# Start-up reordering in the fused trunk kernel: queues for the first loads, deferred constant loads, and later RMS statistics and bias-strip products

A Trainium2 kernel in Tile, reviewed for correctness before it was run.

## The reference

~~~python
import math
import jax, jax.numpy as jnp
from jax import lax
import numpy as np
D_MODEL = 2048
BATCH = 1
SEQ = 256
DEPTH = 1
BRANCH_WIDTH = 1024
N_BRANCH = 3
DIL_PAIRS = ((128, 1), (512, 4), (2048, 16))
N_DIL_GROUPS = 3
A_HEADS = 8
A_HEAD_DIM = 128
HY_BANDS = 16
HY_EMB_DIM = 1 + 2 * HY_BANDS
HY_FFN = 64
HY_ORDER = 2
HY_SHORT = 3
HY_TARGET = 1e-2
HY_FAST_PCT = 0.3
HY_SLOW_PCT = 1.5
C_HEADS = 8
C_QK_DIM = 64
C_V_DIM = 128
Q_BLOCK = 128
N_BUCKETS = 32
REL_MAX_DIST = 1024
N_BIAS_HEADS = N_DIL_GROUPS * A_HEADS + C_HEADS
NORM_EPS = 1e-6
NEG = -1e30
A_QKV_COLS = N_DIL_GROUPS * 3 * A_HEADS * A_HEAD_DIM
B_IN_COLS = (HY_ORDER + 1) * BRANCH_WIDTH
C_QKV_COLS = 2 * 2 * C_HEADS * C_QK_DIM + C_HEADS * C_V_DIM
MERGE_COLS = N_BRANCH * D_MODEL
COL_SIZES = (A_QKV_COLS, BRANCH_WIDTH, B_IN_COLS, BRANCH_WIDTH, C_QKV_COLS, BRANCH_WIDTH, MERGE_COLS)
IN_COLS = int(sum(COL_SIZES))
SPLITS = [int(s) for s in np.cumsum(COL_SIZES)[:-1]]
kernel_name = "hybrid_dilated_hyena_diffattn_encoder"
def rms_norm(x, g):
    xf = x.astype(jnp.float32)
    y = xf * lax.rsqrt(jnp.mean(xf * xf, axis=-1, keepdims=True) + NORM_EPS)
    return (y * g.astype(jnp.float32)).astype(x.dtype)
def t5_bucket(rel):
    nb = N_BUCKETS // 2
    max_exact = nb // 2
    ret = (rel > 0).astype(jnp.int32) * nb
    n = jnp.abs(rel)
    nf = jnp.maximum(n, 1).astype(jnp.float32)
    large = max_exact + (jnp.log(nf / max_exact) / math.log(REL_MAX_DIST / max_exact) * (nb - max_exact)).astype(jnp.int32)
    large = jnp.minimum(large, nb - 1)
    return ret + jnp.where(n < max_exact, n, large)
def dilated_group(q, k, v, bias_tab, dil, reach):
    B, S, H, hd = q.shape
    n = S // dil
    blk = reach
    nb = -(-n // blk)
    n_pad = nb * blk
    def split_res(t):
        return t.reshape(B, n, dil, H, hd).transpose(0, 2, 3, 1, 4)
    qs, ks, vs = split_res(q), split_res(k), split_res(v)
    qb = jnp.pad(qs, ((0, 0), (0, 0), (0, 0), (0, n_pad - n), (0, 0))).reshape(B, dil, H, nb, blk, hd)
    def band(t):
        tp = jnp.pad(t, ((0, 0), (0, 0), (0, 0), (blk, n_pad - n + blk), (0, 0)))
        tb = tp.reshape(B, dil, H, nb + 2, blk, hd)
        return jnp.concatenate([tb[:, :, :, :-2], tb[:, :, :, 1:-1], tb[:, :, :, 2:]], axis=4)
    kb, vb = band(ks), band(vs)
    t_idx = jnp.arange(blk)[:, None]
    u_idx = jnp.arange(3 * blk)[None, :]
    rel = u_idx - blk - t_idx
    m_k = jnp.arange(nb)[:, None, None] * blk - blk + u_idx
    valid = (jnp.abs(rel) <= reach)[None] & (m_k >= 0) & (m_k < n)
    bias = bias_tab[t5_bucket(rel * dil)].astype(jnp.float32).transpose(2, 0, 1)
    scale = 1.0 / math.sqrt(hd)
    logits = jnp.einsum('bdhnqc,bdhnkc->bdhnqk', qb, kb, preferred_element_type=jnp.float32) * scale
    logits = jnp.where(valid[None, None, None], logits + bias[None, None, :, None], NEG)
    lse = jax.nn.logsumexp(logits, axis=-1)
    p = jnp.exp(logits - lse[..., None])
    o = jnp.einsum('bdhnqk,bdhnkc->bdhnqc', p.astype(v.dtype), vb)
    o = o.reshape(B, dil, H, n_pad, hd)[:, :, :, :n].transpose(0, 3, 1, 2, 4).reshape(B, S, H, hd)
    lse = lse.reshape(B, dil, H, n_pad)[..., :n].transpose(0, 3, 1, 2).reshape(B, S, H)
    return o, lse
def diff_attention(q, k, v, lam, bias_tab):
    B, S, H, _, dq = q.shape
    nqb = S // Q_BLOCK
    qb = q.reshape(B, nqb, Q_BLOCK, H, 2, dq).transpose(1, 0, 2, 3, 4, 5)
    kpos = jnp.arange(S)
    scale = 1.0 / math.sqrt(dq)
    def one_block(args):
        qblk, bi = args
        qpos = bi * Q_BLOCK + jnp.arange(Q_BLOCK)
        bias = bias_tab[t5_bucket(kpos[None, :] - qpos[:, None])].astype(jnp.float32).transpose(2, 0, 1)
        logits = jnp.einsum('bqhcd,bkhcd->bhcqk', qblk, k, preferred_element_type=jnp.float32) * scale
        p = jax.nn.softmax(logits + bias[None, :, None], axis=-1)
        a = p[:, :, 0] - lam * p[:, :, 1]
        return jnp.einsum('bhqk,bkhd->bqhd', a.astype(v.dtype), v)
    o = lax.map(one_block, (qb, jnp.arange(nqb)))
    return o.transpose(1, 0, 2, 3, 4).reshape(B, S, H, v.shape[-1])
def short_conv(u, w):
    C = u.shape[-1]
    pad = HY_SHORT // 2
    return lax.conv_general_dilated(u, w[:, None, :].astype(u.dtype), window_strides=(1,), padding=((pad, pad),),
                                    dimension_numbers=('NWC', 'WIO', 'NWC'), feature_group_count=C)
def hyena_filters(L, w1, b1, freq, w2, b2, w3):
    f32 = jnp.float32
    t = jnp.linspace(0.0, 1.0, L, dtype=f32)[:, None]
    w = 2.0 * math.pi * jnp.arange(L, dtype=f32)[:, None] / L
    fb = jnp.linspace(1e-4, HY_BANDS - 1, HY_BANDS, dtype=f32)[None]
    z = jnp.concatenate([t, jnp.cos(fb * w), -jnp.sin(fb * w)], axis=-1)
    freq = freq.astype(f32)
    hid = jnp.sin(freq[0] * (z @ w1.astype(f32) + b1.astype(f32)))
    hid = jnp.sin(freq[1] * (hid @ w2.astype(f32) + b2.astype(f32)))
    h = (hid @ w3.astype(f32)).reshape(L, HY_ORDER, 2, BRANCH_WIDTH)
    max_decay = math.log(HY_TARGET) / HY_FAST_PCT
    min_decay = math.log(HY_TARGET) / HY_SLOW_PCT
    deltas = jnp.linspace(min_decay, max_decay, BRANCH_WIDTH, dtype=f32)
    decay = jnp.exp(-t * jnp.abs(deltas)[None])
    return h * decay[:, None, None, :]
def fft_conv(z, h):
    L = z.shape[1]
    n = 2 * L
    Z = jnp.fft.rfft(z, n=n, axis=1)
    Hf = jnp.fft.rfft(h, n=n, axis=0)
    return jnp.fft.irfft(Z * Hf[None], n=n, axis=1)[:, :L]
def bidir_long_conv(z, h_fwd, h_bwd, skip):
    zf = z.astype(jnp.float32)
    y = fft_conv(zf, h_fwd) + jnp.flip(fft_conv(jnp.flip(zf, 1), h_bwd), 1) + skip.astype(jnp.float32) * zf
    return y.astype(z.dtype)
def setup_inputs(seed: int = 0) -> dict:
    key = jax.random.key(seed)
    ks = jax.random.split(key, 20)
    f32 = jnp.float32
    nrm = lambda k, shape, s: jax.random.normal(k, shape, f32) * s
    return {
        "x": nrm(ks[0], (BATCH, SEQ, D_MODEL), 1.0),
        "norm_g": 1.0 + nrm(ks[1], (DEPTH, D_MODEL), 0.02),
        "final_g": 1.0 + nrm(ks[2], (D_MODEL,), 0.02),
        "w_in": nrm(ks[3], (DEPTH, D_MODEL, IN_COLS), D_MODEL ** -0.5),
        "merge_b": nrm(ks[4], (DEPTH, N_BRANCH, D_MODEL), 0.02),
        "rel_bias": nrm(ks[5], (N_BUCKETS, N_BIAS_HEADS), 0.2),
        "hy_conv": nrm(ks[6], (DEPTH, HY_SHORT, B_IN_COLS), HY_SHORT ** -0.5),
        "hy_w1": nrm(ks[7], (DEPTH, HY_EMB_DIM, HY_FFN), HY_EMB_DIM ** -0.5),
        "hy_b1": nrm(ks[8], (DEPTH, HY_FFN), 0.1),
        "hy_freq": 1.0 + nrm(ks[9], (DEPTH, 2, HY_FFN), 0.05),
        "hy_w2": nrm(ks[10], (DEPTH, HY_FFN, HY_FFN), HY_FFN ** -0.5),
        "hy_b2": nrm(ks[11], (DEPTH, HY_FFN), 0.1),
        "hy_w3": nrm(ks[12], (DEPTH, HY_FFN, HY_ORDER * 2 * BRANCH_WIDTH), 0.05 * HY_FFN ** -0.5),
        "hy_skip": nrm(ks[13], (DEPTH, HY_ORDER, BRANCH_WIDTH), 0.5),
        "diff_lam": nrm(ks[14], (DEPTH, 4, C_QK_DIM), 0.1),
        "diff_g": 1.0 + nrm(ks[15], (DEPTH, C_V_DIM), 0.02),
        "w_proj": nrm(ks[16], (DEPTH, N_BRANCH, BRANCH_WIDTH, D_MODEL), BRANCH_WIDTH ** -0.5),
        "w_out": nrm(ks[17], (DEPTH, D_MODEL, D_MODEL), D_MODEL ** -0.5),
    }
def reference(x, norm_g, final_g, w_in, merge_b, rel_bias, hy_conv, hy_w1, hy_b1, hy_freq, hy_w2, hy_b2, hy_w3,
              hy_skip, diff_lam, diff_g, w_proj, w_out):
    B, S, _ = x.shape
    W = BRANCH_WIDTH
    for l in range(DEPTH):
        h = rms_norm(x, norm_g[l])
        proj = h @ w_in[l]
        a_qkv, a_gate, b_in, b_gate, c_qkv, c_gate, merge = jnp.split(proj, SPLITS, axis=-1)
        a_qkv = a_qkv.reshape(B, S, N_DIL_GROUPS, 3, A_HEADS, A_HEAD_DIM)
        outs, lses = [], []
        for g, (win, dil) in enumerate(DIL_PAIRS):
            o_g, lse_g = dilated_group(a_qkv[:, :, g, 0], a_qkv[:, :, g, 1], a_qkv[:, :, g, 2],
                                       rel_bias[:, g * A_HEADS:(g + 1) * A_HEADS], dil, win // (2 * dil))
            outs.append(o_g)
            lses.append(lse_g)
        wts = jax.nn.softmax(jnp.stack(lses), axis=0)
        a_out = jnp.einsum('gbsh,gbshd->bshd', wts, jnp.stack(outs).astype(jnp.float32)).astype(x.dtype)
        a_out = a_out.reshape(B, S, W) * jax.nn.silu(a_gate)
        u = short_conv(b_in, hy_conv[l])
        v, x1, x2 = jnp.split(u, 3, axis=-1)
        filt = hyena_filters(S, hy_w1[l], hy_b1[l], hy_freq[l], hy_w2[l], hy_b2[l], hy_w3[l])
        z = v
        for o, gate in enumerate((x1, x2)):
            z = gate * bidir_long_conv(z, filt[:, o, 0], filt[:, o, 1], hy_skip[l, o])
        b_out = z * jax.nn.silu(b_gate)
        qk_w = 2 * C_HEADS * C_QK_DIM
        cq = c_qkv[..., :qk_w].reshape(B, S, C_HEADS, 2, C_QK_DIM)
        ck = c_qkv[..., qk_w:2 * qk_w].reshape(B, S, C_HEADS, 2, C_QK_DIM)
        cv = c_qkv[..., 2 * qk_w:].reshape(B, S, C_HEADS, C_V_DIM)
        lam_init = 0.8 - 0.6 * math.exp(-0.3 * l)
        dl = diff_lam[l].astype(jnp.float32)
        lam = jnp.exp(jnp.sum(dl[0] * dl[1])) - jnp.exp(jnp.sum(dl[2] * dl[3])) + lam_init
        c_o = diff_attention(cq, ck, cv, lam, rel_bias[:, N_DIL_GROUPS * A_HEADS:])
        c_o = rms_norm(c_o, diff_g[l]) * (1.0 - lam_init)
        c_out = c_o.reshape(B, S, W) * jax.nn.silu(c_gate)
        branches = jnp.stack([a_out, b_out, c_out], axis=2)
        proj_b = jnp.einsum('bsnw,nwd->bsnd', branches, w_proj[l])
        gates = jax.nn.sigmoid(merge.reshape(B, S, N_BRANCH, D_MODEL) + merge_b[l])
        y = jnp.sum(gates * proj_b, axis=2)
        x = x + y @ w_out[l]
    return rms_norm(x, final_g)
_drawn_inputs = setup_inputs
def setup_inputs(seed=0):
    import zlib
    import numpy as np
    out = dict(_drawn_inputs(seed))
    spreads = {}
    factors = {'norm_g': 4.696,
     'final_g': 7.653,
     'merge_b': 8.0,
     'hy_b1': 8.0,
     'hy_freq': 8.0,
     'hy_b2': 8.0,
     'diff_g': 64.0,
     'rel_bias': 3.768}
    for name, (base, spread) in spreads.items():
        noise = np.random.default_rng([zlib.crc32(name.encode()), seed]).standard_normal(out[name].shape)
        drawn = base * np.exp(spread * noise) if base else spread * noise
        out[name] = __import__('jax').numpy.asarray(drawn.astype(out[name].dtype))
    for name, factor in factors.items():
        out[name] = (out[name] * factor).astype(out[name].dtype)
    return out
~~~

## The kernel before

This version passed the check below.

Parts that the change does not touch are left out, as marked.

~~~python
import math
from contextlib import ExitStack
import numpy as np
import concourse.bass as bass
import concourse.tile as tile
from concourse import mybir
from concourse._compat import with_exitstack
F32 = mybir.dt.float32
F32R = mybir.dt.float32r
AF = mybir.ActivationFunctionType
OP = mybir.AluOpType
S = 256
D = 2048
KT = 16
BW = 1024
HEADS = 8
NEG = 1e30
EPS = 1e-6
PSUM = bass.MemoryType.PSUM
DRAM = bass.MemoryType.DRAM
TWO_PI = 2.0 * math.pi
MAGIC = 12582912.0
# ... lines 23 to 25 left out
PI_CLAMP = 3.1415925
# ... lines 27 to 66 left out
UNITS = _plan()
NU = len(UNITS)
NS = 4
def _stream(w_in, w_proj, w_out):
# ... lines 71 to 73 left out
    wp = w_proj.reshape(3, 8, 128, D)
    for q in range(NS):
        dst = ws[q].reshape(128, NS, 4, 128)
        for j in range(NS):
            c = UNITS[j]["c"]
            dst[:, j] = wi[4 * q:4 * q + 4, :, c:c + 128].transpose(1, 0, 2)
    for i, u in enumerate(UNITS):
        if i < NS:
            continue
        if u["lay"] == "b":
            ws[i].reshape(128, KT, 128)[:] = wi[:, :, u["c"]:u["c"] + 128].transpose(1, 0, 2)
        elif u["lay"] == "a":
            src = wi if u["src"] == "w_in" else wo
            dst = ws[i].reshape(128, u["nk"], u["n"])
# ... lines 88 to 106 left out
def _constants():
    c = {}
    m = np.arange(256) - 127
    d = np.clip(np.concatenate([2 * m - 1, 2 * m, 2 * m + 1]), -255, 255)
    oh = np.zeros((35, 768), np.float32)
    oh[_bucket(d), np.arange(768)] = -1.0
    oh[32] = np.where(np.abs(d) <= 64, 0.0, NEG)
    oh[33] = np.where(d % 4 == 0, 0.0, NEG)
    oh[34] = np.where(d % 16 == 0, 0.0, NEG)
    c["onehot"] = oh
    ind = np.zeros((3, 32), np.float32)
    for g in range(3):
        ind[g, 8 * g:8 * g + 8] = 1.0
    c["tabl"] = ind
    i = np.arange(128)[:, None].astype(np.float64)
    w = 2 * np.pi * (np.arange(128)[None] + 0.5) / 512
    mats = [np.cos(w * 2 * i), np.sin(w * 2 * i), np.cos(w * (2 * i + 1)), np.sin(w * (2 * i + 1))]
    c["dft"] = np.stack([x for x in mats], 1).astype(np.float32)
    c["idft"] = np.stack([x.T / 256.0 for x in mats], 1).astype(np.float32)
    L = S
    t = np.linspace(0.0, 1.0, L)[:, None]
    wv = 2.0 * math.pi * np.arange(L)[:, None] / L
    fb = np.linspace(1e-4, 15, 16)[None]
    z = np.concatenate([t, np.cos(fb * wv), -np.sin(fb * wv)], -1)
    c["zT"] = np.ascontiguousarray(z[_order()].T).astype(np.float32)
    deltas = np.abs(np.linspace(math.log(1e-2) / 1.5, math.log(1e-2) / 0.3, BW))[None]
    decay = np.exp(-t * deltas)[_order()]
    c["decay"] = np.ascontiguousarray(
        decay.reshape(2, 128, 4, 256).transpose(2, 1, 0, 3)).astype(np.float32)
    c["ident"] = np.eye(128, dtype=np.float32)
    return c
@with_exitstack
def trunk_kernel(ctx: ExitStack, tc: tile.TileContext, A, out, dbg=None):
    nc = tc.nc
    ctx.enter_context(tc.manual_schedule())
    base = ctx.enter_context(tc.tile_pool(name="base", bufs=1))
    psum = ctx.enter_context(tc.tile_pool(name="psum", bufs=1, space=PSUM))
    dram = ctx.enter_context(tc.tile_pool(name="dram", bufs=1, space=DRAM))
    phase = {}
    raw, hl, acc_of = {}, {}, {}
    def load(i):
        if i < NU:
            raw[i] = base.tile([128, 2048], F32, name=f"raw{i}", tag="raw", bufs=3)
            n = 2 if i < NS else 1
            for h in range(n):
                c = slice(2048 // n * h, 2048 // n * (h + 1))
                nc.sync.dma_start(raw[i][:, c], A["ws"][i][:, c])
    def split_part(i, h, c):
        if (i, h) not in hl:
            hl[i, h] = base.tile([128, 2, 1024], F32R, name=f"hl{i}_{h}", tag="hl", bufs=4)
        t = hl[i, h][:, :, c]
        src = raw[i][:, 1024 * h:1024 * h + 1024][:, c]
        nc.scalar.copy(t[:, 0], src)
        nc.vector.tensor_tensor(t[:, 1], src, t[:, 0].bitcast(F32), op=OP.subtract)
    def split_half(i, h):
        if i < NU:
            split_part(i, h, slice(0, 1024))
    def k1(name):
        return base.tile([128, 256], F32, name=name, tag="k1", bufs=8)
    def slab(name, shape, dt=F32):
        return base.tile(shape, dt, name=name, tag="slab", bufs=14)
    def k4(name, shape, dt=F32):
        return phase["ab"].tile(shape, dt, name=name, tag="k4", bufs=6)
    ab_ctx = ExitStack()
    phase["ab"] = ab_ctx.enter_context(tc.tile_pool(name="ab", bufs=1))
    ones = base.tile([128, 128], F32, name="ones")
    nc.vector.memset(ones, 1.0)
    eps = base.tile([128, 1], F32, name="eps")
    nc.vector.memset(eps, EPS)
    warm = base.tile([128, 1], F32, name="warm")
    norm_g = base.tile([128, KT], F32, name="norm_g")
    nc.sync.dma_start(norm_g, A["norm_g"])
    raw[0] = base.tile([128, 2048], F32, name="raw0", tag="raw", bufs=3)
    xt = [k4(f"xt{c}", [128, 4, 256]) for c in range(4)]
    def load_x(c, k0=0, k1=4):
        nc.sync.dma_start(xt[c][:, k0:k1], A["xT"][:, 4 * c + k0:4 * c + k1, :])
    for j in range(2):
        load_x(0, 2 * j, 2 * j + 2)
        c = slice(512 * j, 512 * j + 512)
        nc.sync.dma_start(raw[0][:, c], A["ws"][0][:, c])
    nc.sync.dma_start(raw[0][:, 1024:2048], A["ws"][0][:, 1024:2048])
    for i in (1, 2):
        load_x(i)
        load(i)
    load_x(3)
    nc.scalar.activation(warm, eps, AF.Sqrt)
    def const(name, shape, eng=None, tag=None):
        if tag:
            t = base.tile(shape, F32, name=name, tag="k1", bufs=8)
        else:
            t = base.tile(shape, F32, name=name)
        (eng or nc.gpsimd).dma_start(t, A[name])
        return t
    ident = const("ident", [128, 128])
    oh = slab("oh", [35, 768])
    nc.gpsimd.dma_start(oh, A["onehot"])
    tabl = const("tabl", [35, 32])
    wps = psum.tile([128, 128], F32, name="wps", tag="pa")
    for j in range(16):
        nc.tensor.matmul(wps, ones, ones, start=j == 0, stop=j == 15)
    ps_strip = psum.tile([32, 2, 512], F32, name="ps_strip", tag="pb")
    def strip_products():
        for j in range(2):
            nc.tensor.matmul(ps_strip[:, j, 0:384], tabl, oh[:, 384 * j:384 * j + 384],
                             start=True, stop=True)
    w1 = const("w1", [33, 128], tag="k1")
    zT = const("zT", [33, 256], tag="k1")
    fparam = const("fparam", [128, 4])
    w2 = const("w2", [64, 128], tag="k1")
    dft = slab("dft", [128, 4, 128])
    nc.gpsimd.dma_start(dft, A["dft"])
    idft = const("idft", [128, 4, 128])
    convw = const("convw", [128, 24, 3])
    merge_b = const("merge_b", [128, 48])
    diff_g = const("diff_g", [128, 1])
    convraw = []
    for j in range(2):
        t = base.tile([128, 260], F32, name=f"convraw{j}")
        nc.vector.memset(t[:, 0:1], 0.0)
        nc.vector.memset(t[:, 258:260], 0.0)
        convraw.append(t)
    xg = [slab(f"xg{j}", [128, 2, 512], F32R) for j in range(8)]
    def split_x(k):
        g = norm_g[:, k:k + 1]
        o = xg[k // 2][:, k % 2]
        x = xt[k // 4][:, k % 4]
        nc.scalar.activation(o[:, 0:256], x, AF.Copy, scale=g)
        nc.vector.scalar_tensor_tensor(o[:, 256:512], x, g, o[:, 0:256].bitcast(F32),
                                       op0=OP.mult, op1=OP.subtract)
    split_x(0)
    split_part(0, 0, slice(0, 512))
    for k in (1, 2, 3):
        split_x(k)
    split_part(0, 0, slice(512, 1024))
    split_half(0, 1)
    hT = base.tile([128, KT, 512], F32R, name="hT")
    rstd = base.tile([128, 256], F32, name="rstd")
    sq = base.tile([128, 2, 2], F32, name="sq")
    tok = {}
    def stats_load(j):
        tok[j] = k4(f"tok{j}", [128, 1024])
        nc.sync.dma_start(tok[j], A["x"][j // 2][:, 1024 * (j % 2):1024 * (j % 2) + 1024])
    def stats_square(j):
        nc.scalar.activation(tok[j], tok[j], AF.Square, accum_out=sq[:, j // 2, j % 2:j % 2 + 1])
    def stats_rstd():
        tot = base.tile([128, 2], F32, name="tot")
        nc.vector.tensor_tensor(tot, sq[:, :, 0], sq[:, :, 1], op=OP.add)
        pst = psum.tile([128, 256], F32, name="pst", tag="pa")
        for m in range(2):
            nc.tensor.transpose(pst[:, 128 * m:128 * m + 128], tot[:, m:m + 1].to_broadcast([128, 128]), ident)
        std = k1("std")
        nc.scalar.activation(std, pst, AF.Sqrt, scale=1.0 / D, bias=eps)
        nc.vector.reciprocal(rstd, std)
    def t_norm():
        t = {}
        for c in range(10):
# ... lines 263 to 269 left out
            if c < 8:
                t[c] = k4(f"hf{c}", [128, 2, 256])
                for k in range(2):
                    nc.vector.scalar_tensor_tensor(t[c][:, k], xt[c // 2][:, 2 * (c % 2) + k],
                                                   norm_g[:, 2 * c + k:2 * c + k + 1], rstd,
                                                   op0=OP.mult, op1=OP.mult)
            yield
    strips = dram.tile([32, 3, 256], F32, name="strips")
    def t_strips():
        st = k4("strip_sb", [32, 2, 384])
        nc.scalar.copy(st, ps_strip[:, :, 0:384])
        nc.gpsimd.dma_start(strips.rearrange("h s m -> h (s m)"), st.rearrange("h a m -> h (a m)"))
        yield
    hidHL = base.tile([128, 256], F32R, name="hidHL")
    dftHL = base.tile([128, 2, 4, 128], F32R, name="dftHL")
    idftHL = base.tile([128, 2, 4, 128], F32R, name="idftHL")
    def sine(ps, j, name):
        arg = k1(name + "a")
        nc.vector.tensor_scalar(arg, ps, fparam[:, 2 * j:2 * j + 1], fparam[:, 2 * j + 1:2 * j + 2],
                                op0=OP.add, op1=OP.mult)
        kk = k1(name + "k")
        nc.vector.tensor_scalar(kk, arg, 1.0 / TWO_PI, MAGIC, op0=OP.mult, op1=OP.add)
        nc.vector.tensor_scalar(kk, kk, MAGIC, None, op0=OP.subtract)
        for cst in (_C1, _C2, _C3):
            nc.vector.scalar_tensor_tensor(arg, kk, -cst, arg, op0=OP.mult, op1=OP.add)
        nc.vector.tensor_scalar(arg, arg, PI_CLAMP, -PI_CLAMP, op0=OP.min, op1=OP.max)
        yield
        o = k1(name + "s")
        nc.scalar.activation(o, arg, AF.Sin)
        return o
    def t_hidden():
        ps = psum.tile([128, 256], F32, name="ps_h1", tag="pb")
        nc.tensor.matmul(ps, w1, zT, start=True, stop=True)
        h1 = yield from sine(ps, 0, "h1")
        yield
        ps = psum.tile([128, 256], F32, name="ps_h2", tag="pb")
        nc.tensor.matmul(ps, w2, h1[0:64], start=True, stop=True)
        h2 = yield from sine(ps, 1, "h2")
        nc.scalar.copy(hidHL, h2)
        nc.vector.tensor_tensor(hidHL[64:128], h2[64:128], hidHL[64:128].bitcast(F32), op=OP.subtract)
        yield
        nc.scalar.copy(dftHL[:, 0], dft)
        nc.vector.tensor_tensor(dftHL[:, 1], dft, dftHL[:, 0].bitcast(F32), op=OP.subtract)
        nc.scalar.copy(idftHL[:, 0], idft)
        nc.vector.tensor_tensor(idftHL[:, 1], idft, idftHL[:, 0].bitcast(F32), op=OP.subtract)
        yield
    def mm3(o, lh, ll, rh, rl, start, stop):
# ... lines 317 to 325 left out
    def forward(xh, xl, zname):
        ps = psum.tile([128, 2, 2, 256], F32, name="ps_f" + zname, tag="pb")
# ... lines 328 to 331 left out
        ev = phase["ab"].tile([128, 2, 256], F32, name="ev" + zname, tag="ev", bufs=1)
# ... lines 333 to 338 left out
    G = {}
    def filt_load(qd, o):
        w3 = k4(f"w3_{qd}_{o}", [128, 2, 256])
        nc.gpsimd.dma_start(w3, A["w3"][qd, o])
        sk = k1(f"sk{qd}_{o}")
        nc.gpsimd.dma_start(sk[0:1], A["skip"][o:o + 1, 256 * qd:256 * qd + 256])
        if o == 0:
            dc = phase["ab"].tile([128, 2, 256], F32, name=f"dc{qd}", tag="dc", bufs=1)
            nc.gpsimd.dma_start(dc, A["decay"][qd])
            decay[qd] = dc
        return w3, sk
    def t_filter(qd, o):
# ... lines 351 to 360 left out
        ps = psum.tile([128, 2, 2, 256], F32, name=f"ps_ef{qd}_{o}", tag="pb")
# ... lines 362 to 374 left out
    U = {}
# ... lines 376 to 387 left out
    def t_hyena(qd):
        yield
        ps = psum.tile([128, 2, 2, 256], F32, name=f"ps_t{qd}", tag="pb")
        for s in range(2):
            for ct in range(2):
                for tt in range(2):
                    nc.tensor.transpose(ps[:, s, tt, 128 * ct:128 * ct + 128],
                                        U[qd, s, ct][:, 128 * tt:128 * tt + 128], ident)
        vh = k4(f"vh{qd}", [128, 2, 2, 256], F32R)
        nc.scalar.copy(vh[:, 0], ps[:, 0])
        nc.vector.tensor_tensor(vh[:, 1], ps[:, 0], vh[:, 0].bitcast(F32), op=OP.subtract)
        x1 = phase["ab"].tile([128, 2, 256], F32, name=f"x1_{qd}", tag="x1", bufs=1)
# ... lines 400 to 406 left out
        ps = psum.tile([128, 2, 256], F32, name=f"ps_i{qd}", tag="pb")
# ... lines 408 to 421 left out
        ps = psum.tile([128, 2, 256], F32, name=f"ps_o{qd}", tag="pb")
        for ct in range(2):
            for par in range(2):
                for f in range(2):
                    nc.tensor.matmul(ps[:, ct, 128 * par:128 * par + 128],
                                     p[:, par, f, 128 * ct:128 * ct + 128], idft[:, 2 * par + f],
                                     start=f == 0, stop=f == 1)
        b = br[1][qd // 2][:, 2 * (qd % 2):2 * (qd % 2) + 2]
        nc.vector.tensor_tensor(b, ps, b, op=OP.mult)
        yield
    QK, V = {}, {}
    toeplitz = lambda row, seg, n, rs=0: bass.AP(
        tensor=strips.tensor, offset=strips.offset + row * 768 + seg * 256,
        ap=[[1, 128], [rs or 256, n], [1, 128]])
    ABIAS = {}
    def load_abias(h):
        t = phase["ab"].tile([128, 6, 128], F32, name=f"ab{h}", tag="ab", bufs=2)
        nc.gpsimd.dma_start(t[:, 0:3], toeplitz(h, 0, 3))
        nc.gpsimd.dma_start(t[:, 3:5], toeplitz(8 + h, 1, 2, 8 * 768))
        ABIAS[h] = t
    def t_attn_a(h):
# ... lines 443 to 445 left out
        lg = psum.tile([128, 2, 512], F32, name=f"lg{h}", tag="pa")
# ... lines 447 to 451 left out
        P = k4(f"P{h}", [128, 2, 512])
        mx = base.tile([128, 2], F32, name=f"mx{h}", tag="mx", bufs=2)
        sm = base.tile([128, 2], F32, name=f"sm{h}", tag="sm", bufs=2)
# ... lines 455 to 466 left out
        rc = base.tile([128, 2], F32, name=f"rc{h}", tag="rc", bufs=2)
        nc.vector.reciprocal(rc, sm)
        for qt in range(2):
            nc.vector.tensor_scalar(P[:, qt], P[:, qt], rc[:, qt:qt + 1], None, op0=OP.mult)
        if h + 2 < HEADS:
            load_abias(h + 2)
        yield
        pt = psum.tile([128, 8, 128], F32, name=f"pt{h}", tag="pa")
        for kt in range(2):
            for qt in range(2):
                nc.tensor.transpose(pt[:, 2 * kt + qt], P[:, qt, 128 * kt:128 * kt + 128], ident)
        for g in (1, 2):
            for qt in range(2):
                nc.tensor.transpose(pt[:, 2 + 2 * g + qt], P[:, qt, 128 + 128 * g:256 + 128 * g], ident)
        PTh = k4(f"PTh{h}", [128, 2, 2, 256], F32R)
        PTg = k4(f"PTg{h}", [128, 4, 128])
# ... lines 483 to 487 left out
        av = psum.tile([128, 2, 128], F32, name=f"av{h}", tag="pa")
# ... lines 489 to 498 left out
    CBIAS = {}
    def load_cbias(h):
        t = phase["c"].tile([128, 3, 128], F32, name=f"cb{h}", tag="cb", bufs=2)
        nc.gpsimd.dma_start(t, toeplitz(24 + h, 0, 3))
        CBIAS[h] = t
    nlam = base.tile([128, 1], F32, name="nlam")
    def lam_init():
        lamp = k1("lamp").rearrange("p (a d) -> p a d", a=4)
        nc.gpsimd.dma_start(lamp, bass.AP(tensor=A["lamp"].tensor, offset=A["lamp"].offset,
                                          ap=[[0, 128], [64, 4], [1, 64]]))
        pr = k1("lam_p")
        prv = pr[:, 0:128].rearrange("p (a d) -> p a d", a=2)
        lv = lamp.rearrange("p (a b) d -> p a b d", a=2)
        nc.vector.tensor_tensor(prv, lv[:, :, 0], lv[:, :, 1], op=OP.mult)
        e = base.tile([128, 2], F32, name="lam_e")
# ... lines 514 to 517 left out
    def t_attn_c(h):
        qk, v, cb = QK["c", h], V["c", h // 4], CBIAS[h]
        v0 = 128 * (h % 4)
        lg = psum.tile([128, 2, 2, 256], F32, name=f"clg{h}", tag="pa")
# ... lines 522 to 526 left out
        P = phase["c"].tile([128, 2, 2, 256], F32, name=f"cP{h}", tag="cP", bufs=1)
        mx = base.tile([128, 4], F32, name=f"cmx{h}", tag="cmx", bufs=2)
        sm = base.tile([128, 4], F32, name=f"csm{h}", tag="csm", bufs=2)
# ... lines 530 to 538 left out
        rc = base.tile([128, 2, 2], F32, name=f"crc{h}", tag="crc", bufs=2)
        nc.vector.reciprocal(rc, sm.rearrange("p (a b) -> p a b", a=2))
        nc.vector.tensor_tensor(rc[:, :, 1], rc[:, :, 1], nlam.to_broadcast([128, 2]), op=OP.mult)
        for qt in range(2):
            nc.vector.tensor_scalar(P[:, qt, 0], P[:, qt, 0], rc[:, qt, 0:1], None, op0=OP.mult)
            nc.vector.scalar_tensor_tensor(P[:, qt, 0], P[:, qt, 1], rc[:, qt, 1:2], P[:, qt, 0],
                                           op0=OP.mult, op1=OP.add)
# ... lines 546 to 548 left out
        pt = psum.tile([128, 2, 256], F32, name=f"cpt{h}", tag="pa")
        for kt in range(2):
            for qt in range(2):
                nc.tensor.transpose(pt[:, kt, 128 * qt:128 * qt + 128],
                                    P[:, qt, 0, 128 * kt:128 * kt + 128], ident)
        PT = phase["c"].tile([128, 2, 2, 256], F32R, name=f"cPT{h}", tag="cPT", bufs=1)
        nc.scalar.copy(PT[:, 0], pt)
        nc.vector.tensor_tensor(PT[:, 1], pt, PT[:, 0].bitcast(F32), op=OP.subtract)
        yield "late"
        av = psum.tile([128, 2, 128], F32, name=f"cav{h}", tag="pa")
# ... lines 559 to 564 left out
    CO = {}
    def t_cnorm():
        co = CO["o"]
        ms = base.tile([128, 16], F32, name="ms")
        ps = psum.tile([128, 16], F32, name="ps_ms", tag="pb")
        prev = None
        for hp in range(5):
            if prev is not None:
                for j in range(4):
                    c = 4 * (hp - 1) + j
                    nc.tensor.matmul(ps[:, c:c + 1], prev[:, j // 2, 128 * (j % 2):128 * (j % 2) + 128],
                                     ones[:, 0:1], start=True, stop=True)
            if hp < 4:
                prev = phase["c"].tile([128, 2, 256], F32, name=f"csq{hp}", tag="qkc", bufs=3)
# ... lines 579 to 581 left out
        nc.vector.reciprocal(ms, ms)
        nc.vector.tensor_scalar(ms, ms, 1.0 - (0.8 - 0.6 * math.exp(0.0)), None, op0=OP.mult)
        yield
        for j in range(2):
            pb = psum.tile([128, 8, 128], F32, name=f"ps_bc{j}", tag="pb")
            for c in range(8):
                cc = 8 * j + c
                nc.tensor.transpose(pb[:, c], ms[:, cc:cc + 1].to_broadcast([128, 128]), ident)
            b = br[2][j].rearrange("p h i -> p (h i)")
            cj = co[:, 4 * j:4 * j + 4].rearrange("p h i -> p (h i)")
            nc.vector.scalar_tensor_tensor(b, cj, diff_g, b, op0=OP.mult, op1=OP.mult)
            nc.vector.tensor_tensor(b, pb.rearrange("p c i -> p (c i)"), b, op=OP.mult)
            yield
    BHL = {}
# ... lines 596 to 605 left out
    def slab2(name, shape, dt=F32):
        return phase["n"].tile(shape, dt, name=name, tag="slab2", bufs=6)
# ... lines 608 to 614 left out
    def new_acc(i, j=0):
        t = psum.tile([128, 512], F32, name=f"acc{i}_{j}", tag="acc", bufs=4)
        return t
    def mm_unit(i, h, ms=(0, 1)):
        u = UNITS[i]
        t = hl[i, h]
        if i < NS:
            for j in (2 * h, 2 * h + 1):
                if i == 0:
                    acc_of[j] = new_acc(j)
                acc = acc_of[j]
                for k in range(4):
# ... lines 627 to 629 left out
                    nc.tensor.matmul(acc[:, 0:256], t[:, 1, c], m[:, 0:256],
                                     start=False, stop=i == NS - 1 and k == 3)
        elif u["lay"] in "bp":
            if u["lay"] == "p":
                acc = acc_of[i, h] = new_acc(i, h)
# ... lines 635 to 640 left out
            for j, kt in enumerate(ks):
                if u["lay"] == "p":
                    m = BHL[u["n"]][kt // 2][:, kt % 2]
                elif i < i_conv:
                    m = xg[kt // 2][:, kt % 2]
                else:
# ... lines 647 to 649 left out
                nc.tensor.matmul(acc[:, 0:256], t[:, 1, 128 * j:128 * j + 128], m[:, 0:256],
                                 start=False, stop=last and j == 7)
        else:
            n, nk = u["n"], u["nk"]
            if u["t"] == 0 and h == 0 and 0 in ms:
                acc_a["cur"] = [new_acc(i, m) for m in range(2)]
            acc = acc_a["cur"]
            for j in range(nk // 2):
                kt = u["t"] * nk + h * (nk // 2) + j
                src = yHL[kt // 2][:, kt % 2] if u["kind"] == "out" else hT[:, kt]
                wh, wl = t[:, 0, n * j:n * j + n], t[:, 1, n * j:n * j + n]
                for m in ms:
                    xh, xl = src[:, 128 * m:128 * m + 128], src[:, 256 + 128 * m:384 + 128 * m]
                    o = acc[m][:, 0:n]
                    nc.tensor.matmul(o, xh, wh, start=kt == 0, stop=False)
                    nc.tensor.matmul(o, xh, wl, start=False, stop=False)
                    nc.tensor.matmul(o, xl, wh, start=False, stop=kt == KT - 1)
            acc_of[i] = acc
    def half_b(acc, nm, scale=1.0):
        t = base.tile([128, 256], F32, name="eb" + nm, tag="eb", bufs=2)
        if scale == 1.0:
            nc.scalar.copy(t, acc[:, 256:512])
        else:
            nc.scalar.mul(t, acc[:, 256:512], scale)
        return t
    def summed(acc, nm, dst, scale=1.0):
        eb = half_b(acc, nm, scale)
        if scale == 1.0:
            nc.vector.tensor_tensor(dst, acc[:, 0:256], eb, op=OP.add)
        else:
            nc.vector.scalar_tensor_tensor(dst, acc[:, 0:256], scale, eb, op0=OP.mult, op1=OP.add)
    tasks = {"a": [], "b": []}
    queued = []
    place = {"a": None, "b": None}
    def ev_gate(i, u):
        if u["i"] % 4 == 0:
            br[u["br"]].append(slab(f"br{u['br']}_{u['i']}", [128, 4, 256]))
        d = br[u["br"]][u["i"] // 4][:, u["i"] % 4]
        summed(acc_of[i], f"{i}", d)
        if i < i_conv:
            nc.vector.tensor_tensor(d, d, rstd, op=OP.mult)
        yield
        nc.scalar.activation(d, d, AF.Silu)
    def ev_conv(i, u):
        eb = half_b(acc_of[i], f"{i}")
        cr = convraw[i % 2]
        ct = u["s"] * 8 + u["qd"] * 2 + u["ct"]
        v129 = cr[:, 1:259].rearrange("p (a b) -> p a b", a=2)[:, ::-1, 0:128]
        v130 = cr.rearrange("p (a b) -> p a b", a=2)
        p2 = lambda x: x.rearrange("p (a b) -> p a b", a=2)
        nc.vector.tensor_tensor(v129, p2(acc_of[i][:, 0:256]), p2(eb), op=OP.add)
        yield
        uu = k1(f"u{i}")
        nc.scalar.activation(p2(uu), v129, AF.Copy, scale=convw[:, ct, 1:2])
        yield
        nc.vector.scalar_tensor_tensor(p2(uu), v130[:, :, 0:128], convw[:, ct, 0:1], p2(uu),
                                       op0=OP.mult, op1=OP.add)
        nc.vector.scalar_tensor_tensor(p2(uu), v130[:, :, 1:129], convw[:, ct, 2:3], p2(uu),
                                       op0=OP.mult, op1=OP.add)
        U[u["qd"], u["s"], u["ct"]] = uu
        if u["s"] == 2:
            b = br[1][u["qd"] // 2][:, 2 * (u["qd"] % 2) + u["ct"]]
            nc.vector.tensor_tensor(b, uu, b, op=OP.mult)
        if u["s"] == 1 and u["ct"] == 1:
            tasks["b"].append(t_hyena(u["qd"]))
            if u["qd"] < 3:
                tasks["b"].append(t_filter(u["qd"] + 1, 0))
    def ev_av(i, u):
        if not u["last"]:
            return
        acc = acc_of[i]
        if u["off"] == 0:
            V["a", u["pair"]] = v1, v2 = (slab(f"va{u['pair']}", [128, 2, 2, 256], F32R),
                                          slab(f"vb{u['pair']}", [128, 2, 2, 256]))
            for m in range(2):
                nc.scalar.copy(v1[:, m, 0], acc[m][:, 0:256])
                nc.scalar.copy(v2[:, m, 0], acc[m][:, 256:512])
            yield
            for m in range(2):
# ... lines 729 to 734 left out
    def ev_aqk(i, u):
# ... lines 736 to 738 left out
        qk, qk2 = QK["a", h]
        d = k1(f"qk{i}") if g == 0 else qk2[:, 2 * g - 2 + sd]
        if sd == 0:
            put_q(i, d, -1.0 / math.sqrt(128))
# ... lines 743 to 766 left out
    def ev_cqk(i, u):
        h = u["h"]
        t = k1(f"cqk{i}")
        lo, hi = slice(0, 64), slice(64, 128)
        if u["s"] == 0:
            qk = QK["c", h] = phase["c"].tile([128, 6, 256], F32R, name=f"qkc{h}", tag="qkc", bufs=3)
# ... lines 773 to 795 left out
    def ev_merge(i, u):
        sg[u["n"], u["d"]] = k1(f"mg{i}")
        summed(acc_of[i], f"{i}", sg[u["n"], u["d"]])
        yield
        if u["n"]:
            sigmoid(u["n"], u["d"])
    def sigmoid(n, d):
        nc.scalar.activation(sg[n, d], sg[n, d], AF.Sigmoid, bias=merge_b[:, 16 * n + d:16 * n + d + 1])
    def ev_proj(i, u):
        n = u["n"]
# ... lines 806 to 810 left out
        for j in range(2):
            d = 2 * u["dp"] + j
            yd = y[d // 4][:, d % 4]
            t = k1(f"pj{i}_{j}")
            summed(acc_of[i, j], f"{i}_{j}", t)
            if n == 0:
# ... lines 817 to 823 left out
                o = yHL[d // 2][:, d % 2]
                nc.scalar.copy(o[:, 0:256], yd)
                nc.vector.tensor_tensor(o[:, 256:512], yd, o[:, 0:256].bitcast(F32), op=OP.subtract)
            yield
    def add_out(i, ch, m):
        c = 512 * (ch % 2)
        x = xres[m][ch // 2][:, c:c + 512]
        nc.vector.tensor_tensor(x, acc_of[i][m], x, op=OP.add)
        nc.scalar.activation(fin["sq"], x, AF.Square, accum_out=fin["ss"][m][:, ch:ch + 1])
        nc.vector.tensor_tensor(x, x, fin["g"][ch // 2][:, c:c + 512], op=OP.mult)
    def ev_out(i, u):
        if not u["last"]:
            return
        for m in range(2):
            add_out(i, u["ch"], m)
            yield
    EV = dict(gate=ev_gate, conv=ev_conv, av=ev_av, aqk=ev_aqk, cv=ev_cv, cqk=ev_cqk,
              merge=ev_merge, proj=ev_proj, out=ev_out)
    def step(q):
        while tasks[q]:
            try:
                place[q] = next(tasks[q][0])
                return
            except StopIteration:
                tasks[q].pop(0)
        place[q] = None
    def drain(q):
        while tasks[q]:
            step(q)
    tasks["b"] += [t_strips(), t_norm(), t_hidden(), t_filter(0, 0)]
    first = {}
    for i, u in enumerate(UNITS):
        first.setdefault((u["kind"], u.get("br"), u.get("n") if u["kind"] in ("merge",) else None), i)
    i_conv = first["conv", None, None]
    i_cgate = first["gate", 2, None]
    i_c = first["cv", None, None]
    i_n = [first["merge", None, n] for n in range(3)]
    i_out = first["out", None, None]
    c_ctx, n_ctx = ExitStack(), ExitStack()
    for i in range(NU):
        if i == i_conv:
            load_abias(0)
            load_abias(1)
        if i == i_c:
            drain("a")
            drain("b")
            ab_ctx.close()
            phase["c"] = c_ctx.enter_context(tc.tile_pool(name="c", bufs=1))
            CO["o"] = phase["c"].tile([128, 8, 256], F32, name="co")
            for h in range(2):
                load_cbias(h)
            lam_init()
            tasks["b"].append(t_bsplit(0, slab))
        if i == i_n[0] + 18:
            drain("a")
            c_ctx.close()
            phase["n"] = n_ctx.enter_context(tc.tile_pool(name="n", bufs=1))
            tasks["b"].append(t_bsplit(1, slab2))
        if i == i_n[1] + 10:
            tasks["b"].append(t_bsplit(2, slab))
        if i == i_out:
            for m in range(2):
                xres.append([])
                for j in range(2):
                    t = slab2(f"xres{m}_{j}", [128, 1024])
                    nc.gpsimd.dma_start(t, A["x"][m][:, 1024 * j:1024 * j + 1024])
                    xres[m].append(t)
                fin.setdefault("ss", []).append(base.tile([128, 4], F32, name=f"ss{m}"))
            fin["g"] = []
            for j in range(2):
                t = slab(f"fing{j}", [128, 1024])
                nc.gpsimd.dma_start(t, bass.AP(tensor=A["final_g"].tensor,
                                               offset=A["final_g"].offset + 1024 * j,
                                               ap=[[0, 128], [1, 1024]]))
                fin["g"].append(t)
            fin["sq"] = phase["n"].tile([128, 512], F32, name="fsq")
            nc.scalar.activation(fin["sq"][:, 0:1], eps, AF.Sqrt)
        if i < NS:
            evs = []
        elif i == NS:
            evs = [0, 1]
        elif i == NS + 1:
            evs = [2, 3, 4]
        else:
            evs = [i - 1]
        evs = [EV[UNITS[e]["kind"]](e, UNITS[e]) for e in evs]
        for e in evs:
            next(e, None)
        if i < NS - 1:
            for k in range(4 * i + 4, 4 * i + 8):
                split_x(k)
        split_half(i + 1, 0)
        for e in evs:
            next(e, None)
        split_half(i + 1, 1)
        for e in evs:
            for _ in e:
                pass
        load(i + 3)
        if i in (0, 1):
            stats_load(2 * i)
            stats_load(2 * i + 1)
        if i in (2, 3):
            stats_square(2 * i - 4)
            stats_square(2 * i - 3)
        if i >= NU - 2:
            continue
        mm_unit(i, 0)
        if i == 1:
            strip_products()
        late = [q for q in "ab" if place[q] == "late"]
        if i > NS - 1:
            for q in "ab":
                if q not in late:
                    step(q)
        mm_unit(i, 1)
        for q in late:
            step(q)
        for q, t in queued:
            tasks[q].append(t)
        del queued[:]
        if i == NS - 1:
            stats_rstd()
    for m in range(2):
        st = base.tile([128, 4], F32, name=f"st{m}")
        nc.vector.tensor_reduce(st[:, 0:1], fin["ss"][m][:, 0:3], axis=mybir.AxisListType.X, op=OP.add)
        nc.vector.tensor_scalar(st[:, 0:1], st[:, 0:1], 1.0 / D, EPS, op0=OP.mult, op1=OP.add)
        for i in (NU - 2, NU - 1):
            for h in range(2):
                mm_unit(i, h, (m,))
        o0, o1 = xres[m]
        for j in range(2):
            c = slice(512 + 256 * j, 768 + 256 * j)
            nc.vector.tensor_tensor(o1[:, c], acc_of[NU - 1][m][:, 256 * j:256 * j + 256], o1[:, c], op=OP.add)
        nc.scalar.activation(fin["sq"][:, 0:256], o1[:, 512:768], AF.Square, accum_out=st[:, 1:2])
        nc.vector.scalar_tensor_tensor(fin["sq"][:, 256:512], o1[:, 768:1024], 1.0, o1[:, 768:1024],
                                       op0=OP.mult, op1=OP.mult, accum_out=st[:, 2:3])
        nc.vector.tensor_tensor(st[:, 3:4], st[:, 1:2], st[:, 2:3], op=OP.add)
        nc.scalar.activation(st[:, 3:4], st[:, 3:4], AF.Sqrt, scale=1.0 / D, bias=st[:, 0:1])
        rs = st[:, 3:4]
        nc.vector.reciprocal(rs, rs)
        nc.scalar.activation(o0[:, 0:512], o0[:, 0:512], AF.Copy, scale=rs)
        nc.scalar.activation(o0[:, 512:896], o0[:, 512:896], AF.Copy, scale=rs)
        nc.vector.tensor_scalar(o1[:, 0:512], o1[:, 0:512], rs, None, op0=OP.mult)
        nc.sync.dma_start(out[m][:, 1024:1536], o1[:, 0:512])
        nc.vector.tensor_scalar(o0[:, 896:1024], o0[:, 896:1024], rs, None, op0=OP.mult)
        nc.vector.scalar_tensor_tensor(o1[:, 512:1024], o1[:, 512:1024], rs, fin["g"][1][:, 512:1024],
                                       op0=OP.mult, op1=OP.mult)
        nc.scalar.dma_start(out[m][:, 0:512], o0[:, 0:512])
        nc.sync.dma_start(out[m][:, 512:1024], o0[:, 512:1024])
        nc.scalar.dma_start(out[m][:, 1536:2048], o1[:, 512:1024])
    n_ctx.close()
def _arrays(x, norm_g, final_g, w_in, merge_b, rel_bias, hy_conv, hy_w1, hy_b1, hy_freq, hy_w2, hy_b2,
            hy_w3, hy_skip, diff_lam, diff_g, w_proj, w_out):
    a = _constants()
    pi = _order()
    x2 = x[0]
    a["ws"] = _stream(w_in[0], w_proj[0], w_out[0])
    a["xT"] = x2[pi].T.reshape(KT, 128, S).transpose(1, 0, 2)
    a["x"] = x2[pi].reshape(2, 128, D)
    a["norm_g"] = norm_g[0].reshape(KT, 128).T
    a["final_g"] = final_g
    a["merge_b"] = merge_b[0].reshape(48, 128).T
    a["tabl"] = np.concatenate([rel_bias, a["tabl"]], 0)
    a["convw"] = hy_conv[0].reshape(3, 24, 128).transpose(2, 1, 0)
    a["w1"] = np.concatenate([hy_w1[0]] * 2, 1)
    a["w2"] = np.concatenate([hy_w2[0]] * 2, 1)
    fp = np.stack([hy_b1[0], hy_freq[0, 0], hy_b2[0], hy_freq[0, 1]], 1)
    a["fparam"] = np.concatenate([fp, fp], 0)
    w3 = hy_w3[0].reshape(64, 2, 2, 4, 256).transpose(3, 1, 0, 2, 4)
    a["w3"] = np.concatenate([w3, w3], 2)
    a["skip"] = hy_skip[0]
    a["lamp"] = diff_lam[0]
    a["diff_g"] = diff_g[0].reshape(128, 1)
    return {k: np.ascontiguousarray(v) for k, v in a.items()}
def kernel(**inputs):
# ... lines 1000 to 1004 left out
    for k, v in arrays.items():
        aps[k] = nc.dram_tensor(f"in_{k}", v.shape, mybir.dt.from_np(v.dtype), kind="ExternalInput").ap()
        feed[f"in_{k}"] = v
    o = nc.dram_tensor("out_0", (S, D), F32, kind="ExternalOutput").ap()
# ... lines 1009 to 1014 left out
~~~

## The change

The change clears the start of the kernel for the data that the first matmuls need. `norm_g` and the first block of `xT` are issued from the scalar queue beside the first weights on sync. The twelve constants are gathered into `load_consts()` and issued on the sync queue at trip 2. The token statistics move one trip later, and `stats_rstd()` and `strip_products()` run at trip `NS + 2`. The first gate evacuations keep their raw sums in `early` and are finished at trip `NS + 3`, once `rstd` exists.

~~~diff
--- before.py
+++ after.py
@@ -174,33 +174,31 @@
     eps = base.tile([128, 1], F32, name="eps")
     nc.vector.memset(eps, EPS)
     warm = base.tile([128, 1], F32, name="warm")
     norm_g = base.tile([128, KT], F32, name="norm_g")
-    nc.sync.dma_start(norm_g, A["norm_g"])
+    nc.scalar.dma_start(norm_g, A["norm_g"])
     raw[0] = base.tile([128, 2048], F32, name="raw0", tag="raw", bufs=3)
     xt = [k4(f"xt{c}", [128, 4, 256]) for c in range(4)]
-    def load_x(c, k0=0, k1=4):
-        nc.sync.dma_start(xt[c][:, k0:k1], A["xT"][:, 4 * c + k0:4 * c + k1, :])
+    def load_x(c, k0=0, k1=4, eng=nc.sync):
+        eng.dma_start(xt[c][:, k0:k1], A["xT"][:, 4 * c + k0:4 * c + k1, :])
     for j in range(2):
-        load_x(0, 2 * j, 2 * j + 2)
+        load_x(0, 2 * j, 2 * j + 2, nc.scalar)
         c = slice(512 * j, 512 * j + 512)
         nc.sync.dma_start(raw[0][:, c], A["ws"][0][:, c])
     nc.sync.dma_start(raw[0][:, 1024:2048], A["ws"][0][:, 1024:2048])
     for i in (1, 2):
         load_x(i)
         load(i)
     load_x(3)
     nc.scalar.activation(warm, eps, AF.Sqrt)
-    def const(name, shape, eng=None, tag=None):
+    def const(name, shape, tag=None):
         if tag:
             t = base.tile(shape, F32, name=name, tag="k1", bufs=8)
         else:
             t = base.tile(shape, F32, name=name)
-        (eng or nc.gpsimd).dma_start(t, A[name])
         return t
     ident = const("ident", [128, 128])
     oh = slab("oh", [35, 768])
-    nc.gpsimd.dma_start(oh, A["onehot"])
     tabl = const("tabl", [35, 32])
     wps = psum.tile([128, 128], F32, name="wps", tag="pa")
     for j in range(16):
         nc.tensor.matmul(wps, ones, ones, start=j == 0, stop=j == 15)
@@ -213,13 +211,17 @@
     zT = const("zT", [33, 256], tag="k1")
     fparam = const("fparam", [128, 4])
     w2 = const("w2", [64, 128], tag="k1")
     dft = slab("dft", [128, 4, 128])
-    nc.gpsimd.dma_start(dft, A["dft"])
     idft = const("idft", [128, 4, 128])
     convw = const("convw", [128, 24, 3])
     merge_b = const("merge_b", [128, 48])
     diff_g = const("diff_g", [128, 1])
+    def load_consts():
+        for name, t in (("ident", ident), ("onehot", oh), ("tabl", tabl), ("w1", w1), ("zT", zT),
+                        ("fparam", fparam), ("w2", w2), ("dft", dft), ("idft", idft), ("convw", convw),
+                        ("merge_b", merge_b), ("diff_g", diff_g)):
+            nc.sync.dma_start(t, A[name])
     convraw = []
     for j in range(2):
         t = base.tile([128, 260], F32, name=f"convraw{j}")
         nc.vector.memset(t[:, 0:1], 0.0)
@@ -685,8 +687,9 @@
         if u["i"] % 4 == 0:
             br[u["br"]].append(slab(f"br{u['br']}_{u['i']}", [128, 4, 256]))
         d = br[u["br"]][u["i"] // 4][:, u["i"] % 4]
         summed(acc_of[i], f"{i}", d)
+        yield
         if i < i_conv:
             nc.vector.tensor_tensor(d, d, rstd, op=OP.mult)
         yield
         nc.scalar.activation(d, d, AF.Silu)
@@ -859,8 +862,9 @@
     i_c = first["cv", None, None]
     i_n = [first["merge", None, n] for n in range(3)]
     i_out = first["out", None, None]
     c_ctx, n_ctx = ExitStack(), ExitStack()
+    early = []
     for i in range(NU):
         if i == i_conv:
             load_abias(0)
             load_abias(1)
@@ -908,8 +912,13 @@
             evs = [i - 1]
         evs = [EV[UNITS[e]["kind"]](e, UNITS[e]) for e in evs]
         for e in evs:
             next(e, None)
+        if i <= NS + 2:
+            early += evs
+            evs = []
+        elif i == NS + 3:
+            evs = early + evs
         if i < NS - 1:
             for k in range(4 * i + 4, 4 * i + 8):
                 split_x(k)
         split_half(i + 1, 0)
@@ -919,18 +928,21 @@
         for e in evs:
             for _ in e:
                 pass
         load(i + 3)
-        if i in (0, 1):
-            stats_load(2 * i)
-            stats_load(2 * i + 1)
-        if i in (2, 3):
-            stats_square(2 * i - 4)
-            stats_square(2 * i - 3)
+        if i in (1, 2):
+            stats_load(2 * i - 2)
+            stats_load(2 * i - 1)
+        if i == 2:
+            load_consts()
+        if i in (3, 4):
+            stats_square(2 * i - 6)
+            stats_square(2 * i - 5)
         if i >= NU - 2:
             continue
         mm_unit(i, 0)
-        if i == 1:
+        if i == NS + 2:
+            stats_rstd()
             strip_products()
         late = [q for q in "ab" if place[q] == "late"]
         if i > NS - 1:
             for q in "ab":
@@ -941,10 +953,8 @@
             step(q)
         for q, t in queued:
             tasks[q].append(t)
         del queued[:]
-        if i == NS - 1:
-            stats_rstd()
     for m in range(2):
         st = base.tile([128, 4], F32, name=f"st{m}")
         nc.vector.tensor_reduce(st[:, 0:1], fin["ss"][m][:, 0:3], axis=mybir.AxisListType.X, op=OP.add)
         nc.vector.tensor_scalar(st[:, 0:1], st[:, 0:1], 1.0 / D, EPS, op0=OP.mult, op1=OP.add)
~~~

## The check

The check is the build for the chip, then a run in the instruction-level simulator with its race detector on. The run must end, and the outputs must be finite and agree with the reference within bounds. The ways it can end:

A. it passes
B. a data race: two accesses to the same memory (SBUF, PSUM or DRAM) that nothing orders, a PSUM bank conflict among them
C. a semaphore race: a wait that different increments can meet, or an increment or clear that is not ordered with a wait and can change what the wait sees
D. deadlock or hang: instructions wait on each other for ever, whether the build finds the cycle, the simulator stops, or the run times out
E. NaN or inf turns up in an output or on the way
F. wrong values: finite, but they differ from the reference by more than the check allows
G. a read of memory that was never written or still holds another tile's data, or an access out of bounds
H. the build refuses the kernel: no space, an operand or instruction that the hardware rules do not allow, or a check of the builder such as low-precision accumulation
I. the chip stops the program with an error

## The review, before the run

`manual_schedule()` is active, so code order is the order on each engine; it is also the order in which Tile derives dependencies. A producer must therefore precede its consumer in the code.

**Trip table, with `NS = 4`**
- Trips 1 and 2: `stats_load` 0 to 3. Trip 2 also runs `load_consts()`.
- Trips 3 and 4: `stats_square` 0 to 3.
- Trip 6, after `mm_unit(6, 0)`: `stats_rstd()`, then `strip_products()`.
- Trip 7: `evs = early + evs` finishes the first gates.

**Gates: safe.** The new `yield` separates `summed` from the multiply by `rstd`. Generators from trips 4 to 6 advance only once, so accumulators are still evacuated on time for the four `acc` slots. The rest runs at trip 7, after `rstd` is written. Later gates get three advances and finish.

**Background queue: the least trusted place.** The queue still starts with `tasks["b"] += [t_strips(), t_norm(), t_hidden(), t_filter(0, 0)]`. The stepping condition is still `if i > NS - 1:`, so the first `step("b")` happens at trip 4.
- Trip 4: `t_strips` executes `nc.scalar.copy(st, ps_strip[:, :, 0:384])`. The only writer of `ps_strip` is `strip_products()`, which now runs at trip 6. Before the change it ran at trip 1. The read precedes the first write by two trips, and `ps_strip` has no slot or contents yet. The later matmul becomes a write-after-read and cannot supply the value.
- Trip 5: `t_strips` ends, and the same `step` call enters `t_norm`. With `c = 0` it computes `hf0` from `xt`, `norm_g` and `rstd`. `rstd` is first written by `nc.vector.reciprocal(rstd, std)` inside `stats_rstd()` at trip 6. Before the change this ran at the end of trip 3. This is a second read before a write.

Nothing in the diff delays these tasks: neither the condition nor the task list changes, and `early` holds only evacuation generators. Both consumers are shown with their reads, so the left-out lines cannot rescue them.

**Constants: safe.** `ident`, `oh` and `tabl` are first read at trip 6 and written at trip 2. `w1`, `zT`, `fparam`, `w2`, `dft` and `idft` are read in `t_hidden` or later. `convw`, `merge_b` and `diff_g` are also read only after trip 2. Removing the `eng` parameter of `const` leaves no caller using it.

**Slots: safe.** The `k4` tag has six slots: four `xt` plus `tok0` and `tok1`. `tok2` and `tok3` wait for the squares of trip 3. The sync queue stalls there with the constants behind it. ACT reaches those squares needing only `raw[4]`, whose load was issued at trip 1, so there is no cycle. `strip_sb` waits for a square at trip 4 that precedes it on ACT. The `k1` and `slab` counts do not grow.

**PSUM: banks safe.** The `pa` and `pb` tags take two banks each and `acc` takes four, eight in all. `pst` follows the warm-up tile `wps` in `pa`.

**Queues: safe.** Moving loads between scalar, gpsimd and sync changes the issuing engine only. The Trainium skill's "DMA: Bandwidth & Descriptors" page says all issuing engines feed the same 16 DMA engines. Tile's semaphores still order each load before its readers. No load casts, so sync and scalar may issue them.

**Numerics: no new operation.** Formulas are unchanged apart from their timing.

The failure should appear as a read of a never-written tile, `ps_strip` first. The builder could report it as a slot or allocation error, since the tile has no slot at that read. If it got through, the copy would meet the simulator's NaN fill.

A 2%, B 2%, C 1%, D 8%, E 8%, F 2%, G 69%, H 7%, I 1%

Forecast: G

## The result

The version read memory that it had not written, or went out of bounds.

~~~text
RuntimeError: Attempt to read data for psum tensor ps_strip_115 (id: 2) accessed memory that's uninitialized
~~~

## The repair

A later version passed the same check. Against the failing version:

~~~diff
--- before.py
+++ after.py
@@ -938,25 +938,27 @@
             stats_square(2 * i - 6)
             stats_square(2 * i - 5)
         if i >= NU - 2:
             continue
         mm_unit(i, 0)
         if i == NS + 2:
             stats_rstd()
             strip_products()
         late = [q for q in "ab" if place[q] == "late"]
-        if i > NS - 1:
+        if i > NS + 2:
             for q in "ab":
                 if q not in late:
                     step(q)
         mm_unit(i, 1)
         for q in late:
             step(q)
+        if NS + 2 < i < i_conv:
+            step("b")
         for q, t in queued:
             tasks[q].append(t)
         del queued[:]
     for m in range(2):
         st = base.tile([128, 4], F32, name=f"st{m}")
         nc.vector.tensor_reduce(st[:, 0:1], fin["ss"][m][:, 0:3], axis=mybir.AxisListType.X, op=OP.add)
         nc.vector.tensor_scalar(st[:, 0:1], st[:, 0:1], 1.0 / D, EPS, op0=OP.mult, op1=OP.add)
         for i in (NU - 2, NU - 1):
             for h in range(2):
~~~

## Which parts matter

Each of these was run through the same check:

- only the part of the repair at lines 947 to 947 (from `if i > NS - 1:`) of the failing version: read memory that it had not written, or went out of bounds ("RuntimeError: Attempt to read data for sbuf tensor hT_155 (id: 41) accessed memory that's partially uninitialized")
- only the part of the repair at lines 954 to 954 (from `for q, t in queued:`) of the failing version: read memory that it had not written, or went out of bounds, as before

## Why

The fault is a moved producer whose consumers stayed behind. Under `manual_schedule()` the code order is the order that counts, and a read that comes before the only write has nothing to read.

The change puts the producers at trip 6, because `NS` is 4:

`if i == NS + 2:` followed by `stats_rstd()` and `strip_products()`.

Before the change, `strip_products()` ran at trip 1 and `stats_rstd()` at the end of trip 3. The consumers sit in the background list `tasks["b"] += [t_strips(), t_norm(), t_hidden(), t_filter(0, 0)]`. That list is still stepped under `if i > NS - 1:`, so its first step is at trip 4.

That step enters `t_strips` and issues `nc.scalar.copy(st, ps_strip[:, :, 0:384])`. The matmuls in `strip_products()` are the only shown writers of `ps_strip` and come two trips later. This is the read that the tool names: `ps_strip_115` "accessed memory that's uninitialized". The message gives no trip; the trip is counted from the code.

A second fault of the same kind waits behind it. At trip 5 the step finishes `t_strips` and enters `t_norm`, which reads `rstd` with `c = 0`. The shown writer of `rstd` is in `stats_rstd()`, at trip 6. No run reached that read.

The first hunk of the repair, `if i > NS + 2:`, moves the first step to trip 7. Both producers then precede both consumers. This is a real cure for the reported read, not a silencing, since the writes now come first in code order.

Run alone, however, that hunk fails on `hT`, "partially uninitialized". The three lost trips are the reason. `t_strips` takes one step and `t_norm` takes ten, one for each `c`. With steps from trip 4, `c = 9` falls at trip 14. With steps from trip 7, it falls at trip 17. Units from `i_conv` on no longer use `xg`, and the shown code of the last layout in `mm_unit` reads `hT[:, kt]`. Evidently those reads begin before `t_norm` has finished.

The second hunk, `if NS + 2 < i < i_conv:` with `step("b")`, doubles the pace. Two steps per trip from trip 7 bring `c = 9` to trip 12, provided `i_conv` is later than that. This pays for the delay that the first hunk adds.

Alone, the second hunk failed in the same class as the original. It adds steps only from trip 7, while the trip 4 step still reads `ps_strip`. So both hunks are needed.

The repair leaves the queue choices, `load_consts()`, the `early` list, the new `yield` in `ev_gate` and the later statistics as they were, and that version passed. None of them had to change.

The evidence does not give the value of `i_conv`, nor the left-out lines of `t_norm` that fill `hT`, so the exact deadline is inferred. By reading, `if i > NS + 1:` in the first hunk would also put both writes before their reads, because the producers precede the step within trip 6; this was not run.

## On a chip

It would very likely do harm on a chip, although no chip run is shown. In code order the copy precedes the matmuls, so it would take whatever the bank held, and the bias strips and the logits built from them would be wrong with no error. That rests on the code order and on the Trainium skill's PSUM page, which says that nothing resets PSUM data within a process.

## The review in hindsight

The review named the fault and chose the right letter. The deciding step was to number the trips and set the moved producers against the unmoved condition: "The stepping condition is still `if i > NS - 1:`, so the first `step("b")` happens at trip 4", against `strip_products()` at trip 6. It predicted `ps_strip` as the first tensor reported, and the message names it.

It also found the second early read, `rstd` at trip 5. That remains a reading of the code, since the run stopped earlier.

What the review did not carry further is the other end of the same queue. It did not count when `t_norm` must be finished for the `hT` readers. This is no flaw in the forecast, because the failing version does not start the queue late. It is the count that a repair needs, and the run of the first hunk alone shows it.

## What to carry to other kernels

When a producer is moved later in a hand-ordered schedule, find every consumer, including those inside generators or task lists that a separate condition steps. Number the trips of both. Then count the other end: delaying a task queue also delays what it produces, and here gating the steps alone turned a read of `ps_strip` before its write into a read of `hT` only partly written. A delayed queue may need a faster pace to meet its old deadline.
